# A change to a kernel

A Trainium2 kernel in raw Bass. Each change is traced through the code before it is run; then its result is given, and at the end why.

## The inputs

From the reference program:

~~~python
D_MODEL = 1024
BATCH = 1
SEQ = 512
DEPTH = 1
CHUNK = 64
Q_BLOCK = 128
HEAD_DIM = 64
N_HEADS_SB = 8
N_HEADS_FOX = 8
D_SB = N_HEADS_SB * HEAD_DIM
D_FOX = N_HEADS_FOX * HEAD_DIM
N_BRANCH = 2
IN_SIZES = (D_SB, D_SB, D_SB, D_SB,
            D_FOX, D_FOX, D_FOX, D_FOX,
            N_HEADS_FOX,
            N_BRANCH * D_MODEL)
D_IN = sum(IN_SIZES)
EPS = 1e-6
NEG_BIG = -1e30
N_MEM = 256
MIX_WIDTH = D_MODEL
DA_WIDTH = MIX_WIDTH // 2
CV_WIDTH = MIX_WIDTH - DA_WIDTH
DA_HEADS = 4
DA_VDIM = DA_WIDTH // DA_HEADS
DA_QKDIM = DA_VDIM // 2
ROT_DIM = DA_QKDIM // 4
ROPE_THETA = 500000.0
CV_KERNEL = 31
X_HEADS = 4
X_HEAD_DIM = D_MODEL // X_HEADS
D_FF = 2816
FFN_KERNEL = 3
Q_COLS = DA_HEADS * 2 * DA_QKDIM
K_COLS = DA_HEADS * 2 * DA_QKDIM
V_COLS = DA_HEADS * DA_VDIM
CV_COLS = 2 * CV_WIDTH
IN_COLS = Q_COLS + K_COLS + V_COLS + CV_COLS
_drawn_inputs = setup_inputs
def setup_inputs(seed=0):
    out = dict(first_inputs(seed))
    for name, value in second_inputs(seed + 1).items():
        if name != "x":
            out[name + "_2"] = value
    return out
def setup_inputs(seed=0):
    import zlib
    import numpy as np
    out = dict(_drawn_inputs(seed))
    spreads = {}
    factors = {'norm_g': 5.564,
     'b_gate': 8.0,
     'norm_mix_g_2': 3.1,
     'lam_q1_2': 8.0,
     'lam_k1_2': 2.839,
     'subln_g_2': 5.929,
     'cv_dw_b_2': 3.525,
     'cv_ln_g_2': 6.006,
     'cv_ln_b_2': 6.723,
     'norm_cross_g_2': 8.0,
     'norm_mem_g_2': 8.0,
     'norm_ffn_g_2': 3.988,
     'norm_final_g_2': 2.855}
    for name, (base, spread) in spreads.items():
        noise = np.random.default_rng([zlib.crc32(name.encode()), seed]).standard_normal(out[name].shape)
        drawn = base * np.exp(spread * noise) if base else spread * noise
        out[name] = __import__('jax').numpy.asarray(drawn.astype(out[name].dtype))
    for name, factor in factors.items():
        out[name] = (out[name] * factor).astype(out[name].dtype)
    return out
~~~

## The kernel

This version passes the check below. Parts that the changes do not touch are left out, as marked.

~~~python
from contextlib import ExitStack
import numpy as np
import concourse.bass as bass
from concourse import mybir
F32 = mybir.dt.float32
F32R = mybir.dt.float32r
BF16 = mybir.dt.bfloat16
I32 = mybir.dt.int32
ALU = mybir.AluOpType
ACT = mybir.ActivationFunctionType
AX_X = mybir.AxisListType.X
P = 128
T = 512
# ... lines 14 to 31 left out
N_R = 6
NCON = len(CONSTS) * 128 + 16
def constants():
    i = np.arange(128)
    c = {
        "ident": np.eye(128),
        "tri8": np.where(i[:, None] >= i[None, :], -8.0, 0.0),
        "m8": np.full((128, 128), -8.0),
        "o1024": np.full((128, 128), 2.0 ** -10),
        "o128": np.full((128, 128), 2.0 ** -7),
        "o512": np.full((128, 128), 2.0 ** -9),
        "triu": np.where(i[:, None] <= i[None, :], 1.0, 0.0),
        "one": np.ones((128, 128)),
    }
    rot = np.zeros((128, 128))
    for g in (0, 64):
        for j in range(8):
            rot[g + 8 + j, g + j] = 1.0
            rot[g + j, g + 8 + j] = 1.0
    c["rot"] = rot
    out = np.zeros((128, NCON), np.float32)
    for n, name in enumerate(CONSTS):
        o = n * 128 + (16 if n >= N_R else 0)
# ... lines 55 to 62 stand in the diff
        out[g + 8:g + 16, o + 8] = inv
    out[:, o + 9] = EPS
    return out
def masks():
    row, i = np.arange(128)[:, None], np.arange(128)[None, :]
    return np.concatenate([row == i, np.where(row >= i, NEG, 0.0), np.where(i > row, NEG, 0.0)], axis=1).astype(np.float32)
class Signal:
    def __init__(self, name, step=1):
        self.name, self.step, self.sem, self.n, self.value, self.counting = name, step, None, 0, {}, True
    def up(self, *key):
        self.n += self.step
        if self.counting:
            assert key not in self.value, (self.name, key)
            self.value[key] = self.n
        else:
            assert self.value[key] == self.n, (self.name, key)
        return self.sem, self.step
    def at(self, key):
        return self.value[key]
class Nothing:
    def then_inc(self, sem, n):
        return self
class Engine:
    def __init__(self, e=None):
        self.e, self.passed, self.none = e, {}, Nothing()
    def wait_ge(self, signal, *key):
        if self.e is None:
            return
        n = signal.at(key)
        if self.passed.get(signal.name, 0) < n:
            self.passed[signal.name] = n
            self.e.wait_ge(signal.sem, n)
    def mm(self, out, lhs, rhs, start, stop, skip=False):
        return self.none if self.e is None else self.e.matmul(out, lhs, rhs, start=start, stop=stop,
                                                              skip_group_check=skip)
    def turn(self, out, in_, ident):
        return self.none if self.e is None else self.e.transpose(out, in_, ident)
    def fn(self, out, in_, func, **kw):
        return self.none if self.e is None else self.e.activation(out, in_, func, **kw)
    def tt(self, out, a, b, op):
        return self.none if self.e is None else self.e.tensor_tensor(out, a, b, op)
# ... lines 104 to 109 left out
    def cp(self, out, in_):
        return self.none if self.e is None else self.e.tensor_copy(out, in_)
# ... lines 112 to 115 left out
    def zero(self, out):
        return self.none if self.e is None else self.e.memset(out, 0.0)
    def dma(self, out, in_):
        return self.none if self.e is None else self.e.dma_start(out, in_)
def f32(ap):
    return ap.bitcast(F32)
# ... lines 122 to 133 left out
def unit_order():
# ... lines 135 to 138 left out
    for c, br in ((2, "a"), (3, "a"), (0, "b")):
# ... lines 140 to 163 left out
    for g, (n0, n1) in enumerate(((0, 9), (9, 17), (17, 22))):
# ... lines 165 to 168 left out
PLACE = {u: j for j, u in enumerate(UNITS)}
# ... lines 170 to 178 left out
CO = N_R * 128
def build(nc, args):
    units, gate_w, par, con, msk, xin, memin, posin, lamin, out = args
    kept = nc.dram_tensor("kept", (16, P, T), F32, kind="Internal").ap()
    kept_m = nc.dram_tensor("kept_m", (2, P, KC * M), F32, kind="Internal").ap()
    off = [16512]
    def at(name, shape, dt, offset=None):
        nb = int(np.prod(shape[1:])) * (2 if dt == BF16 else 4)
        if offset is None:
            offset = off[0]
            off[0] += (nb + 31) // 32 * 32
        assert offset + nb <= 229344, (name, offset + nb)
        return nc.alloc_sbuf_tensor_at(name, list(shape), dt, offset=offset)
    w0 = off[0]
    RAW = [at(f"raw{i}", [P, U], F32) for i in range(RING)]
    WH = [at(f"wh{i}", [P, U], F32R) for i in range(RING)]
    WL = [at(f"wl{i}", [P, U], F32R) for i in range(RING)]
    h0 = off[0]
    HH = at("hh", [P, KC, T], F32R)
    HL = at("hl", [P, KC, T], F32R)
    KVT = at("kvt", [P, KC, T], F32, h0)
    MTh = at("mth", [P, KC, M], F32R, h0 + 16384)
    MTl = at("mtl", [P, KC, M], F32R, h0 + 24576)
    TM = [at(f"tm{i}", [P, T], F32) for i in range(7)]
    conr = at("conr", [P, CO + 8], F32R)
    con_raw = at("con_raw", [P, NCON - CO], F32)
    MK = at("mk", [P, 384], BF16)
    par_sb = at("par_sb", [P, NPAR], F32)
    sm = at("sm", [P, 96], F32)
    stat = at("stat", [P, 64], F32)
    nrm = at("nrm", [P, 96], F32)
    sq0 = off[0]
    GT = at("gt", [P, T], F32, sq0 + 2048)
    SQh = [at(f"sqh{i}", [P, T], F32R) for i in range(2)]
    SQl = [at(f"sql{i}", [P, T], F32R) for i in range(2)]
    GE = [at(f"ge{i}", [P, T], F32, sq0 + o) for i, o in enumerate((0, 4096, 6144))]
    base = off[0]
    X = at("x", [P, KC, T], F32)
    a1 = off[0]
    off[0] = base
    SPh = at("sph", [P, 1280], F32R)
    SPl = at("spl", [P, 1280], F32R)
    EWh = at("ewh", [P, 1280], F32R)
    EWl = at("ewl", [P, 1280], F32R)
    PTh = at("pth", [P, 4, T], F32R, base)
    PTl = at("ptl", [P, 4, T], F32R, base + 8192)
    VAh = at("vah", [P, 4, T], F32R)
    VAl = at("val", [P, 4, T], F32R)
    vb0 = off[0]
    VBh = at("vbh", [P, 4, T], F32R)
    VBl = at("vbl", [P, 4, T], F32R)
    MEMT = at("memt", [P, KC, M], F32, vb0)
    MEMl = at("meml", [P, KC, M], F32R, vb0)
    MSQ = at("msq", [P, KC, M], F32, vb0 + 8192)
    MEMh = at("memh", [P, KC, M], F32R, vb0 + 8192)
    MKR = at("mkr", [P, 384], F32, off[0])
    YAh = at("yah", [P, 4, T], F32R)
    yal0 = off[0]
    YAl = at("yal", [P, 4, T], F32R)
    MPh = at("mph", [P, M], F32R, yal0 + 4096)
    MPl = at("mpl", [P, M], F32R, yal0 + 5120)
    MAC = at("mac", [P, M], F32, yal0 + 6144)
    MRB = at("mrb", [P, M], F32, yal0 + 7168)
    qk0 = off[0]
    K2 = [[at(f"k2_{i}{x}", [P, T], F32R) for x in range(2)] for i in range(2)]
    Q2 = [[at(f"q2_{i}{x}", [P, T], F32R) for x in range(2)] for i in range(2)]
    QL0 = [[at(f"ql0_{i}{x}", [P, T], F32R) for x in range(2)] for i in range(2)]
    MG2h = at("mg2h", [P, 4, T], F32R, qk0)
# ... lines 247 to 253 stand in the diff
    o_ada += [h0 + 8192, h0 + 12288, h0 + 24576, h0 + 28672] + [a1 + 8192 + 4096 * x for x in range(3)] + [vb0 + 20480]
    ADA = [at(f"ada{j}", [P, U], F32, o) for j, o in enumerate(o_ada)]
    off[0] = a1
    RB = at("rb", [P, T], F32)
    b2 = off[0]
    CT = at("ct", [P, T], F32)
    STb = at("stb", [P, T], F32)
    cp0 = off[0]
    CPF = at("cpf", [P, 2, T + 30], F32)
    ac0 = off[0]
    off[0] += 4096
    cp1 = off[0]
    CPAh = at("cpah", [P, 2, T + 30], F32R)
    cp2 = off[0]
    CPAl = at("cpal", [P, 2, T + 30], F32R)
    o_ac, o_yc = (ac0, ac0 + 2048, cp1, cp1 + 2176), (cp0, cp0 + 2176, cp2, cp2 + 2176)
    AC = [at(f"ac{j}", [P, T], F32, o_ac[j]) for j in range(4)]
    LM = at("lm", [P, 384], F32, cp0 + 6912)
    v20 = off[0]
    V2h = at("v2h", [P, 4, T], F32R)
    V2l = at("v2l", [P, 4, T], F32R)
# ... lines 275 to 309 left out
    PS = [nc.alloc_psum_tensor(f"ps{i}", [P, T], F32) for i in range(8)]
# ... lines 311 to 318 left out
    l_kept = [sig(f"l_kept{i}", 16) for i in range(3)]
    l_mout, l_min, l_kv = ([sig(f"{n}{i}", 16) for i in range(2)] for n in ("l_mout", "l_min", "l_kv"))
    l_back = [sig(f"l_back{i}", 16) for i in range(6)]
    l_ada = [*l_back, *l_gate, *l_kept, *l_mout, *l_min, l_kv[0]]
# ... lines 323 to 328 left out
    s_vh, s_vl, s_qh, s_ql, s_kh, s_kl, s_sz = (
        sig(n) for n in ("s_vh", "s_vl", "s_qh", "s_ql", "s_kh", "s_kl", "s_sz"))
    s_z, s_relu, s_abs, s_exp, s_ln, s_sp, s_sph, s_spl = (
        sig(n) for n in ("s_z", "s_relu", "s_abs", "s_exp", "s_ln", "s_sp", "s_sph", "s_spl"))
    s_cum, s_ew, s_ewh, s_ewl, s_pv, s_gy, s_yh, s_yl = (
        sig(n) for n in ("s_cum", "s_ew", "s_ewh", "s_ewl", "s_pv", "s_gy", "s_yh", "s_yl"))
    s_fz, s_fd, s_fa, s_fp = sig("s_fz"), sig("s_fd"), sig("s_fa"), sig("s_fp")
# ... lines 336 to 356 left out
    def con_r(name):
        o = CONSTS.index(name) * 128
        return conr[:, o:o + 128]
# ... lines 360 to 365 left out
    def ident(m):
        return con_f("ident").unsqueeze(1).to_broadcast([P, m, 128])
# ... lines 368 to 370 left out
    def tensor_program(pe):
# ... lines 372 to 415 left out
        def spread(norm, b, cols=None, of=None, m=4):
# ... lines 417 to 419 left out
            for n in range(m):
                last = pe.mm(PS[b][:, 128 * n:128 * n + 128], cols[:, n:n + 1].to_broadcast([P, 128]), con_f("ident"),
                             n == 0, n == m - 1, skip=True)
            last.then_inc(*s_spread.up(norm))
        def mask(b, c0, m0, *key):
            pe.mm(PS[b][:, c0:c0 + 128], MK[:, 0:128], MK[:, m0:m0 + 128], False, True).then_inc(*s_z.up(*key))
# ... lines 426 to 460 left out
        def vproj(br, nm, gen, between=None):
            for u in range(4):
# ... lines 463 to 465 left out
                for t in v_rows(br):
# ... lines 467 to 479 left out
                    if u == 3 and t != v_rows(br)[3]:
                        last.then_inc(*s_pv.up(br, "v", t))
# ... lines 482 to 484 left out
        def qkz(br, c, what, part):
            b = qkz_bank(br, c, what)
            hhalf("1", (br + what, c), part, b)
            if part:
                bank[b] = (s_sz, (br, c)) if what == "z" else ({"q": s_ql, "k": s_kl}[what], (br, c, 1))
# ... lines 490 to 510 left out
        def qk_a(h):
# ... lines 512 to 514 left out
            pe.wait_ge(s_fz, "low")
            pe.wait_ge(s_mk, 0)
            for i in (3, 2, 1, 0):
                b, n, k2 = 2 + i, T - 128 * i, K2[p][x][:, i * 128:(i + 1) * 128]
                take(b)
                pe.mm(PS[b][:, 0:n], k2, Q2[p][x][:, i * 128:T], True, False)
                pe.mm(PS[b][:, 0:n], k2, QL0[p][x][:, i * 128:T], False, False)
# ... lines 522 to 536 left out
        def pv_a(h):
# ... lines 538 to 549 left out
            last.then_inc(*s_pv.up("a", h))
            bank[b] = (s_gy, ("a", h))
        def forget(u):
# ... lines 553 to 555 left out
            if u == 2:
                pe.wait_ge(s_fd, "log")
# ... lines 558 to 560 left out
            if u == 3:
                pe.wait_ge(s_fd, "turned")
# ... lines 563 to 567 left out
                bank[1] = (s_fd, ("f",))
# ... lines 569 to 588 left out
            if h == 0:
                gate(0, 0)
                qk_a(1)
                gate(0, 1)
                pv_a(0)
                qkz(br, c, "k", 0)
                continue
            beside_a(br, c, h // 2, h % 2 == 0)
            if h < 7:
                qk_a(h + 1)
            if h % 2 == 0:
                gate(h, 0)
                pv_a(h)
                gate(h, 1)
                qkz(br, c, "k", 0)
                continue
            pv_a(h)
            beside_b(br, c, h // 2, False)
        vproj("b", "bv", "1", forget)
        def qk_b(h):
            c, p, x = h // 2, (h // 2) % 2, h % 2
# ... lines 610 to 621 stand in the diff
            take(b)
            for j in range(nj):
                last = pe.turn(PS[b][:, 128 * j:128 * j + 128], t[:, 128 * j:128 * j + 128], con_f("ident"))
            last.then_inc(*s_turn.up(*key))
            bank[b] = (s_ptl, key)
        def turn_b(h):
            for i in (3, 2, 1, 0):
                pe.wait_ge(s_pn, "b", h, i)
                turn(2 + i, i + 1, TM[3 - i], "b", h, i)
        def pv_b(h):
            c, b = h // 2, 6 + h % 2
            take(b)
            for i in (3, 2, 1, 0):
                pe.wait_ge(s_ptl, "b", h, i)
            for j in range(4):
                vh, vl = (x[:, j, c * 128:(c + 1) * 128] for x in (VBh, VBl))
                pe.wait_ge(s_vl, "b", j)
                pe.mm(PS[b][:, 128 * j:T], vh, PTh[:, j, 128 * j:T], j == 0, False)
                pe.mm(PS[b][:, 128 * j:T], vh, PTl[:, j, 128 * j:T], False, False)
                last = pe.mm(PS[b][:, 128 * j:T], vl, PTh[:, j, 128 * j:T], False, j == 3)
            last.then_inc(*s_pv.up("b", h))
# ... lines 643 to 691 left out
        def out_proj(nm, gen, banks, xh, xl, hs, ls, following, lead=0, end=None, both=False):
            def add(f):
# ... lines 694 to 696 left out
                for x, g in enumerate((gen, gen + "2")):
# ... lines 698 to 771 left out
        def qk_d(n):
# ... lines 773 to 779 left out
            for x, (q, k) in enumerate(((DQh, DKh), (DQh, DKl), (DQl, DKh))):
                for c in range(2):
                    r = HALVES[c][0]
# ... lines 783 to 789 left out
        def pv_d(s):
# ... lines 791 to 801 left out
            last.then_inc(*s_pv.up("d", s))
# ... lines 803 to 937 left out
        def qk_c(h):
            p = h % 2
            for i in range(4):
# ... lines 941 to 950 left out
                last.then_inc(*s_z.up("c", h, i))
# ... lines 952 to 956 left out
        def pv_c(h):
            p = h % 2
            for g in range(2):
# ... lines 960 to 969 left out
                last.then_inc(*s_pv.up("c", h, g))
# ... lines 971 to 992 left out
        def up(f, b):
            hproj("f", ("up", f), b)
            bank[b] = (s_cb, (f,))
# ... lines 996 to 1035 left out
        def last_spread(y):
# ... lines 1037 to 1039 left out
            for n in (2 * y, 2 * y + 1):
                last = pe.mm(PS[b][:, 128 * n:128 * n + 128], ncol("o")[:, n:n + 1].to_broadcast([P, 128]),
# ... lines 1042 to 1048 left out
        for g, (n0, n1) in enumerate(((0, 9), (9, 17), (17, 22))):
# ... lines 1050 to 1093 left out
        c, br = h // 2 + 1, "a"
# ... lines 1095 to 1097 left out
    def qkz_bank(br, c, what):
        return {"q": 0, "k": 1, "z": 7}[what] if (br, c) == ("a", 0) else {"q": 0, "k": 0, "z": 1}[what]
    def q_scale(br):
        return 0.125 if br in ("b", "dq") else 1.0
# ... lines 1102 to 1107 left out
    HALVES = ((slice(0, 64), slice(64, 128)), (slice(64, 128), slice(0, 64)))
# ... lines 1109 to 1116 left out
    def scalar_program(act):
        def hi(name):
# ... lines 1119 to 1124 left out
            act.fn(WH[j % RING][:, :], RAW[j % RING][:, :], ACT.Copy).then_inc(*s_wh.up(name))
# ... lines 1126 to 1145 left out
        for k in range(KC):
            act.wait_ge(s_modc, k // 4)
            act.wait_ge(s_ht, "1", k)
            act.fn(HH[:, k, :], TM[(3 + k) % 7][:, :], ACT.Identity, bias=sm[:, k:k + 1]).then_inc(*s_hh.up("1", k))
# ... lines 1150 to 1155 left out
        def vproj(br, nm, dh):
            for u in range(4):
                if u == 3:
                    for t in v_rows(br):
                        if br == "b":
                            act.wait_ge(l_mout[t // 2], 0)
                        if t != v_rows(br)[3]:
                            act.wait_ge(s_pv, br, "v", t)
                        else:
                            act.wait_ge(s_unit, (nm, 3))
                        if br == "d":
                            act.wait_ge(s_root, "m2", "cols")
                            act.fn(dh[:, t, :], PS[2 + t][:, :], ACT.Copy,
                                   scale=sm[:, 64 + t:65 + t]).then_inc(*s_vh.up(br, t))
                        else:
                            act.fn(dh[:, t, :], PS[2 + t][:, :], ACT.Copy).then_inc(*s_vh.up(br, t))
                if nm != "av" or u >= 2:
                    refill((nm, u))
        def qk_high(br, c, what, heads=(0, 1)):
            p = c % 2
            act.wait_ge(s_unit, (br + what, c))
            if before_q(br, c):
                act.wait_ge(s_z, *before_q(br, c))
# ... lines 1179 to 1184 stand in the diff
                    act.fn(Q2[p][x][own, :], b[own, :], ACT.Copy, scale=q_scale(br))
                    act.fn(Q2[p][x][other, :], b[own, :], ACT.Copy, scale=q_scale(br)).then_inc(*s_qh.up(br, c, x))
            if 1 in heads:
                refill((br + what, c))
        def z_gate(br, c):
            act.wait_ge(s_unit, (br + "z", c))
            if br == "a" and c < 2:
                act.wait_ge(s_hl, "1", 7)
            else:
                act.wait_ge(s_yl, *before_z(br, c))
            act.fn(SZ[c % 2][:, :], PS[qkz_bank(br, c, "z")][:, :], ACT.Silu).then_inc(*s_sz.up(br, c))
            if (br, c) != ("a", 0):
                refill((br + "z", c))
        def gate(n):
            act.wait_ge(s_unit, gate_unit(n))
            if n >= 3:
                act.wait_ge(l_kept[n % 3], n - 3)
            act.fn(GE[n % 3][:, :], PS[1 - n % 2][:, :], ACT.Identity,
                   bias=pcol("b_gate", gate_unit(n)[1])).then_inc(*s_gl.up(n))
            refill(gate_unit(n))
        def qk_a(h):
            for i in (3, 2, 1, 0):
                s1, _ = sb_pair(h, i)
                act.wait_ge(s_abs, h, i)
                act.fn(s1, s1, ACT.Exp, scale=0.125).then_inc(*s_exp.up(h, i))
            for i in (3, 2, 1, 0):
                s1, _ = sb_pair(h, i)
                act.wait_ge(s_exp, h, i)
                act.fn(s1, s1, ACT.Ln, bias=1.0).then_inc(*s_ln.up(h, i))
        def cum_a(h):
            act.wait_ge(s_hl, "1", 7)
            for i in (3, 2, 1, 0):
                n = T - 128 * i
                if i == 3 and h:
                    act.wait_ge(s_ewl, h - 1, 0)
                if i == 2:
                    act.wait_ge(s_sp, h, 1)
                if i == 1:
                    act.wait_ge(s_spl, h, 1)
                if i == 0:
                    act.wait_ge(s_sp, h, 2)
                act.wait_ge(s_cum, h, i)
# ... lines 1227 to 1235 left out
        qk_high("a", 0, "k")
        z_gate("a", 0)
        qk_a(0)
        for h in range(8):
            br, c = z_step(h)
            cum_a(h)
            qk_high(br, c, "qk"[h % 2], (1,) if h % 2 else (0, 1))
            if h == 0:
                refill(("az", 0))
            if h < 7:
                qk_a(h + 1)
            if h % 2:
                z_gate(br, c)
            gate(h)
            if h < 4:
                act.wait_ge(s_mx, 2 * h + 1)
                act.fn(MEMh[:, 2 * h:2 * h + 2, :], MEMT[:, 2 * h:2 * h + 2, :], ACT.Copy).then_inc(*s_mxh.up(h))
        refill(("f", 0))
        act.wait_ge(s_fd, "logit")
        act.fn(TM[0][0:8, :], TM[1][0:8, :], ACT.Abs).then_inc(*s_fa.up("abs"))
        act.wait_ge(s_fa, "abs")
# ... lines 1257 to 1262 stand in the diff
                n, k = 128 * (i + 1), 4 * h + 3 - i
                if h:
                    act.wait_ge(s_turn, "b", h - 1, i)
                else:
                    act.wait_ge(s_fd, "ft")
                act.wait_ge(s_bias, "b", h, i)
                act.fn(TM[3 - i][:, 0:n], PS[2 + i][:, 0:n], ACT.Exp, bias=scol(k, 1),
                       accum_out=scol(k, 2)).then_inc(*s_pe.up("b", h, i))
            for i in (3, 2, 1, 0):
                n, k = 128 * (i + 1), 4 * h + 3 - i
                act.wait_ge(s_rc, "b", h, i)
                act.fn(TM[3 - i][:, 0:n], TM[3 - i][:, 0:n], ACT.Copy, scale=scol(k, 3)).then_inc(*s_pn.up("b", h, i))
        def turn_b(h):
            for i in (3, 2, 1, 0):
                if h:
                    act.wait_ge(s_pv, "b", h - 1)
                else:
                    act.wait_ge(s_pv, "a", 7)
                act.wait_ge(s_turn, "b", h, i)
                act.fn(PTh[:, 0:i + 1, 128 * i:128 * i + 128],
                       PS[2 + i][:, 0:128 * (i + 1)].rearrange("p (j t) -> p j t", j=i + 1),
                       ACT.Copy).then_inc(*s_pth.up("b", h, i))
# ... lines 1285 to 1302 left out
        def residual(gen, f, gain, t, before):
            act.wait_ge(s_x, gen, f)
            act.wait_ge(s_unit, before)
            act.fn(HH[:, f, :], X[:, f, :], ACT.Copy, scale=gain).then_inc(*s_hh.up(gen, f))
# ... lines 1307 to 1344 left out
        def conv_out(x):
            j = 2 + x // 8
            if x % 8 == 7:
                act.wait_ge(s_unit, ("cw", j, 3))
                act.fn(AC[j][:, :], PS[1][:, :], ACT.Identity, bias=pcol("cv_dw_b_2", j)).then_inc(*s_ac.up(j))
        def dproj(h, step):
# ... lines 1351 to 1354 left out
            if nm == "dk":
                act.wait_ge(l_rot, h, 3)
                act.fn(RTh[:, :], PS[b][:, :], ACT.Copy).then_inc(*s_rh.up(nm, h))
# ... lines 1358 to 1362 left out
            act.fn(RX[:, :], PS[b][:, :], ACT.Copy).then_inc(*s_rh.up(nm, h))
# ... lines 1364 to 1369 left out
            for x, o in enumerate((0, 8, 64, 72)):
                act.dma(RS[o:o + 8, :], RX[o ^ 8:(o ^ 8) + 8, :]).then_inc(*l_rot.up(h, x))
# ... lines 1372 to 1383 left out
        def join_d(n):
            m, t1 = 128 * (n % 4 + 1), TM[3 + n % 2]
            act.wait_ge(s_rc, "d", n, 0)
            act.fn(t1[:, 0:m], t1[:, 0:m], ACT.Copy, scale=scol(2 * n, 3)).then_inc(*s_pn.up("d", n))
        def turn_d(n):
            i, o = n % 4, 128 * (n % 2)
            if n >= 2:
                act.wait_ge(s_pv, "d", n // 2 - 1)
            act.wait_ge(s_turn, "d", n)
            act.fn(ATh[:, 0:i + 1, o:o + 128], PS[6][:, 0:128 * (i + 1)].rearrange("p (j t) -> p j t", j=i + 1),
                   ACT.Copy).then_inc(*s_pth.up("d", n))
        def pv_d(s):
            h, q = s // 2, s % 2
            act.wait_ge(s_xn, 7)
            act.wait_ge(s_pv, "d", s)
            act.fn(YF[:, h, 256 * q:256 * q + 256], PS[7][:, 0:256], ACT.Copy).then_inc(*s_yf.up(s))
# ... lines 1400 to 1405 left out
        def kv(p):
            act.wait_ge(s_unit, kv_units(p)[1])
            act.wait_ge(s_unit, ("dk", 3))
            act.fn(KVT[:, p, :], PS[1][:, :], ACT.Copy).then_inc(*s_kv.up(p))
# ... lines 1410 to 1473 left out
        def k_high(h):
            if h >= 2:
                act.wait_ge(s_z, "c", h - 2, 3)
            act.fn(CKh[h % 2][:, :, :], KV[:, h, :].rearrange("p (g m) -> p g m", g=2), ACT.Copy).then_inc(*s_ckh.up(h))
        def v_high(h):
            if h >= 2:
                act.wait_ge(s_pv, "c", h - 2, 1)
            else:
                act.wait_ge(s_unit, ("wo2", 7))
            act.fn(CVh[h % 2][:, :, :], KV[:, 4 + h, :].rearrange("p (g m) -> p g m", g=2),
                   ACT.Copy).then_inc(*s_cvh.up(h))
# ... lines 1485 to 1510 left out
        def turn_c(h):
            for i in range(4):
                if h:
                    act.wait_ge(s_pv, "c", h - 1, 1)
                act.wait_ge(s_turn, "c", h, i)
                act.fn(CPh[:, :, 128 * i:128 * i + 128], PS[2 + i][:, 0:256].rearrange("p (j t) -> p j t", j=2),
                       ACT.Copy).then_inc(*s_pth.up("c", h, i))
        def pv_c(h):
            for g in range(2):
                act.wait_ge(s_cql, 2 * h + g)
                act.wait_ge(s_pv, "c", h, g)
                act.fn(Oh[:, 2 * h + g, :], PS[6 + g][:, :], ACT.Copy).then_inc(*s_oh.up(2 * h + g))
# ... lines 1523 to 1546 left out
        def conv(f, n, t):
# ... lines 1548 to 1553 left out
            act.fn(t[:, :], CB[(2 * n + (f >= 22)) % 4][:, 2:2 + T], ACT.Copy,
# ... lines 1555 to 1557 left out
        for g, (n0, n1) in enumerate(((0, 9), (9, 17), (17, 22))):
# ... lines 1559 to 1597 left out
    def vector_program(dve):
        def split_low(l, src, h, key, s_l):
            dve.tt(l, src, f32(h), ALU.subtract).then_inc(*s_l.up(*key))
# ... lines 1601 to 1606 left out
        def cols_out(norm, b, key):
            dve.wait_ge(s_sum, *key)
            dve.cp(ncol(norm), PS[b][:, 0:4]).then_inc(*s_root.up(norm, "col"))
# ... lines 1610 to 1612 left out
        def spread_out(norm, b, d, n=T):
            dve.wait_ge(s_spread, norm)
            dve.cp(d, PS[b][:, 0:n]).then_inc(*s_root.up(norm, "out"))
        def parts_of(key, t, p):
            dve.cp(SQh[p][:, :], t).then_inc(*s_sqhd.up(*key))
            dve.wait_ge(s_sqhd, *key)
            dve.tt(SQl[p][:, :], t, f32(SQh[p][:, :]), ALU.subtract).then_inc(*s_sqld.up(*key))
# ... lines 1620 to 1660 left out
        def low_row(k):
# ... lines 1662 to 1664 left out
            dve.stt(HL[:, k, :], TM[(3 + k) % 7][:, :], sm[:, k:k + 1], f32(HH[:, k, :]), ALU.add,
                    ALU.subtract).then_inc(*s_hl.up("1", k))
# ... lines 1667 to 1693 left out
        row(5)
        for k in range(4, KC):
            low_row(k)
            if k < 6:
                row(k + 2)
        dve.wait_ge(l_cont, 0)
        dve.cp(conr[:, :], CONT[:, :]).then_inc(*s_conr.up(0))
        dve.wait_ge(l_msk, 0)
        dve.cp(MK[:, :], MKR[:, :]).then_inc(*s_mk.up(0))
        def v_low(br, dh, dl):
            for t in v_rows(br):
                dve.wait_ge(s_vh, br, t)
                if br == "d":
                    dve.stt(dl[:, t, :], PS[2 + t][:, :], sm[:, 64 + t:65 + t], f32(dh[:, t, :]), ALU.mult,
                            ALU.subtract).then_inc(*s_vl.up(br, t))
                else:
                    split_low(dl[:, t, :], PS[2 + t][:, :], dh[:, t, :], (br, t), s_vl)
        def qk_low(br, c, step, heads=(0, 1)):
            p = c % 2
            for x in heads:
                own, other = HALVES[x]
# ... lines 1715 to 1720 stand in the diff
                    dve.wait_ge(s_kh, br, c, x)
                    split_low(K2[p][x][other, :], PS[qkz_bank(br, c, "k")][own, :], K2[p][x][own, :], (br, c, x), s_kl)
        def gate_y(br, h, dh, dl):
            c, z = h // 2, SZ[(h // 2) % 2]
            r = 64 * (h % 2)
            dve.wait_ge(s_pv, br, h)
            dve.wait_ge(s_sz, br, c)
            dve.tt(z[r:r + 64, :], PS[6 + h % 2][r:r + 64, :], z[r:r + 64, :], ALU.mult).then_inc(*s_gy.up(br, h))
            if h % 2:
                dve.wait_ge(s_gy, br, h)
                if br == "b":
                    dve.wait_ge(s_pv, "a", 7)
                dve.cp(dh[:, c, :], z[:, :]).then_inc(*s_yh.up(br, c))
                dve.wait_ge(s_yh, br, c)
                dve.tt(dl[:, c, :], z[:, :], f32(dh[:, c, :]), ALU.subtract).then_inc(*s_yl.up(br, c))
        def qk_a(h):
            for i in (3, 2, 1, 0):
                n, (s1, s2) = T - 128 * i, sb_pair(h, i)
                dve.wait_ge(s_z, "a", h, i)
                dve.ts(s2, PS[2 + i][:, 0:n], 0.125, ALU.mult, 0.0, ALU.max).then_inc(*s_relu.up(h, i))
                dve.wait_ge(s_relu, h, i)
# ... lines 1742 to 1744 left out
            for i in (3, 2, 1, 0):
# ... lines 1746 to 1751 left out
                dve.cp(SPh[:, OFF[i]:OFF[i] + n], s2).then_inc(*s_sph.up(h, i))
                dve.wait_ge(s_sph, h, i)
                dve.tt(SPl[:, OFF[i]:OFF[i] + n], s2, f32(SPh[:, OFF[i]:OFF[i] + n]),
                       ALU.subtract).then_inc(*s_spl.up(h, i))
        def cum_a(h):
            for i in (3, 2, 1, 0):
                n, e = T - 128 * i, sb_tile(h, 9 - i)
                dve.wait_ge(s_ew, h, i)
                if h:
                    dve.wait_ge(s_pv, "a", h - 1)
                dve.cp(EWh[:, OFF[i]:OFF[i] + n], e[:, 0:n]).then_inc(*s_ewh.up(h, i))
                dve.wait_ge(s_ewh, h, i)
                dve.tt(EWl[:, OFF[i]:OFF[i] + n], e[:, 0:n], f32(EWh[:, OFF[i]:OFF[i] + n]),
                       ALU.subtract).then_inc(*s_ewl.up(h, i))
# ... lines 1766 to 1774 left out
        dve.red(MAC[:, :], MSQ[:, :, :].rearrange("p k m -> p m k"), ALU.add).then_inc(*s_mac.up(0))
        dve.wait_ge(s_mac, 0)
        dve.cp(MPh[:, :], MAC[:, :]).then_inc(*s_sqhd.up("mem"))
        dve.wait_ge(s_sqhd, "mem")
        split_low(MPl[:, :], MAC[:, :], MPh[:, :], ("mem",), s_sqld)
        v_low("a", VAh, VAl)
        root_cols("mem", 6, MAC, ("mem",), m=2)
        qk_low("a", 0, 1)
        root_inverse("mem", m=2)
        qk_low("a", 0, 3)
        spread_out("mem", 6, MRB[:, :], n=M)
        qk_a(0)
        for h in range(8):
            br, c = z_step(h)
            cum_a(h)
            if h < 7:
                qk_a(h + 1)
            else:
                pair_low(h)
            gate_y("a", h, YAh, YAl)
            for k in range(2 * h, 2 * h + 2 if h < 4 else 0):
                dve.wait_ge(s_root, "mem", "out")
                dve.stt(MEMT[:, k, :], MEMT[:, k, :], pcol("norm_mem_g_2", k), MRB[:, :], ALU.mult,
                        ALU.mult).then_inc(*s_mx.up(k))
        f0, f1 = TM[0][0:8, :], TM[1][0:8, :]
        dve.wait_ge(s_unit, ("f", 0))
        dve.ts(f1, PS[1][0:8, :], pcol("b_forget", 0, 8), ALU.add).then_inc(*s_fd.up("logit"))
        dve.wait_ge(s_fa, "abs")
        dve.wait_ge(s_fd, "logit")
        dve.ts(f1, f1, 0.0, ALU.min).then_inc(*s_fd.up("neg"))
        dve.wait_ge(s_fa, "ln")
        dve.wait_ge(s_fd, "neg")
        dve.tt(f1, f1, f0, ALU.subtract).then_inc(*s_fd.up("log"))
        dve.wait_ge(s_fp, "turn")
# ... lines 1809 to 1821 stand in the diff
        def share(key, k):
            dve.wait_ge(s_pe, *key)
            dve.recip(scol(k, 3), scol(k, 2)).then_inc(*s_rc.up(*key))
        def qk_b(h):
            for i in (3, 2, 1, 0):
                top(("b", h, i), 4 * h + 3 - i, 2 + i, 128 * (i + 1))
            for i in (3, 2, 1, 0):
                share(("b", h, i), 4 * h + 3 - i)
        def turn_b(h):
            for i in (3, 2, 1, 0):
                o = slice(128 * i, 128 * i + 128)
                dve.wait_ge(s_pth, "b", h, i)
                split_low(PTl[:, 0:i + 1, o], PS[2 + i][:, 0:128 * (i + 1)].rearrange("p (j t) -> p j t", j=i + 1),
                          PTh[:, 0:i + 1, o], ("b", h, i), s_ptl)
        def gate_add(k):
            for x in range(2):
                o, t = MA[:, T * x:T * x + T], gate_tile(k, x)
                dve.wait_ge(l_gate[x], k)
                key = (2, k) if x else (2, k, "half")
                if k == 0:
                    dve.wait_ge(s_pv, "a", 7)
                    dve.ts(o, t[:, :], pcol("c", k), ALU.mult).then_inc(*s_mod.up(*key))
# ... lines 1844 to 1857 left out
        dve.wait_ge(s_pv, "b", 7)
        mod_out(2, 6)
        for f in range(KC):
            t0, t1 = TM[2 * (f % 3)], TM[2 * (f % 3) + 1]
            for x, t in enumerate((t0, t1)):
# ... lines 1863 to 1869 left out
            dve.cp(mg((VBh, MG2h), f), t0[:, :]).then_inc(*s_mh.up(f))
        dve.tt(sm[:, 40:48], prow("final_g", 8), prow("norm_mix_g_2", 8), ALU.mult).then_inc(*s_fm.up(0))
        def tables(n):
            if n == 1:
                dve.wait_ge(l_pos, 0)
                dve.wait_ge(s_unit, ("ob", 3))
                dve.cp(STb[:, :], CT[:, :].bitcast(I32)).then_inc(*s_tab.up(0))
# ... lines 1877 to 1881 left out
                dve.ts(CT[:, :], CT[:, :], MAGIC, ALU.subtract).then_inc(*s_tab.up(3))
# ... lines 1883 to 1901 left out
            if n == 5:
                dve.wait_ge(s_taba, "e")
                dve.tt(sm[:, 30:31], sm[:, 29:30], sm[:, 28:29], ALU.subtract).then_inc(*s_tab.up("d"))
# ... lines 1905 to 1907 left out
        def rows_low(gen, f, gain):
            dve.wait_ge(s_hh, gen, f)
            dve.stt(HL[:, f, :], X[:, f, :], gain, f32(HH[:, f, :]), ALU.mult, ALU.subtract).then_inc(*s_hl.up(gen, f))
# ... lines 1911 to 1956 left out
        for j in range(4):
# ... lines 1958 to 1967 left out
            else:
                dve.tt(t1, t1, t2, ALU.mult).then_inc(*s_cp.up(j))
                dve.wait_ge(s_cp, j)
                dve.cp(CPAh[:, j - 2, 30:30 + T], t1).then_inc(*s_cph.up(j))
# ... lines 1972 to 1978 left out
        def dproj(h, step):
# ... lines 1980 to 1988 left out
            if step % 3 == 2:
# ... lines 1990 to 1999 left out
                if h >= 2:
                    dve.wait_ge(s_z, "d", 4 * h - 5, 1)
                dve.cp(dh[p][:, :], TM[6][:, :]).then_inc(*s_dh.up(nm, h))
# ... lines 2003 to 2029 left out
        def sub_high(h):
            dve.wait_ge(s_sub, h)
            dve.wait_ge(s_z, "d", 11, 1)
            dve.cp(YDh[:, h, :], YF[:, h, :]).then_inc(*s_ydh.up(h))
# ... lines 2034 to 2066 left out
        for n in range(16):
# ... lines 2068 to 2095 left out
            if n == 11:
                dve.wait_ge(s_sum, "ln")
                for j in range(4):
                    dve.tt(AC[j][:, :], PS[0][:, :], AC[j][:, :], ALU.subtract).then_inc(*s_lnd.up(j))
# ... lines 2100 to 2109 left out
        for j in range(4):
            dve.wait_ge(s_lna, j)
            dve.cp(YCh[j][:, :], AC[j][:, :]).then_inc(*s_ych.up(j))
# ... lines 2113 to 2136 left out
        def cq(f):
# ... lines 2138 to 2142 left out
            dve.cp(Oh[:, f, :], t).then_inc(*s_cqh.up(f))
# ... lines 2144 to 2208 left out
        for g, (n0, n1) in enumerate(((0, 9), (9, 17), (17, 22))):
            for n in range(n0, n1):
# ... lines 2211 to 2219 left out
                dve.cp(ZH[:, n % NZ, :], t2).then_inc(*s_zh.up(n))
# ... lines 2221 to 2266 left out
    def pool_program(pool):
        def low(name):
            j = PLACE[name]
            pool.wait_ge(l_raw[j % RING], j)
            if j >= N_ADA + RING:
                pool.wait_ge(s_unit, UNITS[j - RING])
            elif j >= N_ADA + 2:
                pool.wait_ge(s_mod, 0, j - N_ADA + 4)
                if j == N_ADA + 3:
                    pool.wait_ge(s_ada, 0)
            pool.wait_ge(s_wh, name)
            for o in range(0, U, 256):
                w = slice(o, o + 256)
                last = pool.tt(WL[j % RING][:, w], RAW[j % RING][:, w], f32(WH[j % RING][:, w]), ALU.subtract)
            last.then_inc(*s_wl.up(name))
        def refill(name):
            if PLACE[name] + RING < len(UNITS):
                low(UNITS[PLACE[name] + RING])
        def parts(l, src, h, key, s_l):
            pool.tt(l, src, f32(h), ALU.subtract).then_inc(*s_l.up(*key))
        for t in (*QL0[0], *QL0[1]):
            last = pool.zero(f32(t[:, :]))
        last.then_inc(*s_fz.up("low"))
        for j in range(N_ADA, N_ADA + RING):
# ... lines 2291 to 2297 stand in the diff
            refill(name)
            for h in range(4):
                if name == gate_unit(h):
                    pool.wait_ge(s_mxh, h)
                    parts(MEMl[:, 2 * h:2 * h + 2, :], MEMT[:, 2 * h:2 * h + 2, :], MEMh[:, 2 * h:2 * h + 2, :], (h,), s_mxl)
        for u in range(4):
            refill(("oa", u))
            refill(("ob", u))
            for f in (2 * u, 2 * u + 1):
                pool.wait_ge(s_mh, f)
                pool.wait_ge(s_pv, "b", 7)
                parts(mg((VBl, MG2l), f), TM[2 * (f % 3)][:, :], mg((VBh, MG2h), f), (f,), s_ml)
        for f in range(KC):
            refill(("wo", f))
        refill(("u", 0))
        refill(("u", 4))
        pool.wait_ge(s_unit, ("wo", 7))
        pool.zero(CPF[:, :, 0:30]).then_inc(*s_pad.up(0))
        pool.zero(f32(CPAh[:, :, 0:30])).then_inc(*s_pad.up(1))
        pool.zero(f32(CPAl[:, :, 0:30])).then_inc(*s_pad.up(2))
        pool.zero(RS[:, :]).then_inc(*s_pad.up(3))
# ... lines 2319 to 2337 left out
        for i in range(4):
            pool.zero(CB[i][:, 0:2]).then_inc(*s_cbz.up(i))
        for g, (n0, n1) in enumerate(((0, 9), (9, 17), (17, 22))):
# ... lines 2341 to 2349 left out
                refill(("down", g, f))
    def sync_program(sp):
        def raw(j):
            s = j % RING
            if j >= N_ADA + RING:
                sp.wait_ge(s_wh, UNITS[j - RING])
                sp.wait_ge(s_wl, UNITS[j - RING])
            sp.dma(RAW[s][:, :], units[j]).then_inc(*l_raw[s].up(j))
        def gate(k):
            for x in range(2):
                sp.wait_ge(s_pv, "a", 7)
                if k:
                    sp.wait_ge(s_mod, 2, k - 1)
                sp.dma(gate_tile(k, x)[:, :], gate_w[k, :, T * x:T * x + T]).then_inc(*l_gate[x].up(k))
        sp.dma(par_sb[:, :], par).then_inc(*l_par.up(0))
        sp.dma(X[:, 0:4, :], xin[:, 0:4, :]).then_inc(*l_x.up(0))
        sp.dma(con_raw[:, :], con[:, CO:NCON]).then_inc(*l_con.up(0))
        sp.dma(X[:, 4:8, :], xin[:, 4:8, :]).then_inc(*l_xb.up(0))
        for j in range(N_ADA):
            sp.dma(ADA[j][:, :], units[j]).then_inc(*l_ada[j].up("ada"))
            if j in (5, 7, 11, 13):
                raw(N_ADA + (5, 7, 11, 13).index(j))
        def keep(n):
            sp.wait_ge(s_gl, n)
            sp.dma(kept[n, :, :], GE[n % 3][:, :]).then_inc(*l_kept[n % 3].up(n))
        def back(n):
            sp.wait_ge(l_kept[n % 3], n)
            if n < 6:
                sp.wait_ge(s_turn, "b", 7, 0)
                sp.wait_ge(s_mod, 2, 7)
            else:
                sp.wait_ge(s_gs, n // 2 - 3)
                sp.wait_ge(s_ml, n // 2 - 3)
            sp.dma(TM[n % 6][:, :], kept[n, :, :]).then_inc(*l_back[n % 6].up(n))
        b0 = PLACE["bq", 1] + 2 * RING
        for j in range(N_ADA + RING, len(UNITS)):
            done = UNITS[j - 2 * RING] if j >= 2 * RING else None
            if done and done[0] == "g":
                keep(2 * (done[1] % 8) + done[1] // 8)
            for k, first in enumerate((0, 2, 5, 7, 10, 12, 14, 15)):
                if j == b0 + first:
                    gate(k)
            if j == PLACE["oa", 0] + RING + 3:
                for n in range(6):
                    back(n)
            if j == PLACE["oa", 0] + 2 * RING:
                sp.wait_ge(s_pv, "b", 7)
                sp.dma(X[:, :, :], xin).then_inc(*l_x2.up(0))
            for u in range(3):
# ... lines 2399 to 2401 left out
            if j == PLACE["wo", 0] + 2 * RING:
                sp.wait_ge(s_unit, ("ob", 3))
                sp.dma(CT[:, :].bitcast(I32), posin).then_inc(*l_pos.up(0))
                sp.dma(lam(0, 256), lamin).then_inc(*l_lam.up(0))
            if j == N_ADA + RING + 1:
                sp.dma(CONT[:, :], con[:, 0:CO + 8]).then_inc(*l_cont.up(0))
                sp.dma(MKR[:, :], msk).then_inc(*l_msk.up(0))
            if j == N_ADA + RING + 2:
                sp.dma(MEMT[:, :, :], memin).then_inc(*l_mem.up(0))
            if j == PLACE[gate_unit(5)] + 2 * RING:
                sp.wait_ge(s_mxl, 3)
                sp.dma(kept_m[0, :, :], f32(MEMh[:, :, :]).rearrange("p k m -> p (k m)")).then_inc(*l_mout[0].up(0))
                sp.dma(kept_m[1, :, :], f32(MEMl[:, :, :]).rearrange("p k m -> p (k m)")).then_inc(*l_mout[1].up(0))
            if j == PLACE["dk", 3] + 2 * RING:
                sp.wait_ge(s_unit, ("dk", 3))
                for x, t in enumerate((MTh, MTl)):
                    sp.wait_ge(l_mout[x], 0)
                    sp.dma(f32(t[:, :, :]).rearrange("p k m -> p (k m)"), kept_m[x, :, :]).then_inc(*l_min[x].up(0))
            if j == PLACE["cv", 3, 1] + 2 * RING:
                sp.wait_ge(s_pv, "d", 7)
                for x, (p0, p1) in enumerate(((0, 6), (6, 8))):
                    sp.wait_ge(s_kv, p1 - 1)
                    sp.dma(KV[:, p0:p1, :], KVT[:, p0:p1, :]).then_inc(*l_kv[x].up(0))
            raw(j)
        for y in range(2):
            t = slice(256 * y, 256 * y + 256)
            for f in range(KC):
                sp.wait_ge(s_xf, f, y)
                sp.dma(out[f * 128:(f + 1) * 128, t], X[:, f, t]).then_inc(*l_out.up(f, y))
        sp.wait_ge(l_out, 7, 1)
# ... lines 2432 to 2443 left out
def pack_units(order, w):
# ... lines 2445 to 2453 left out
    for n, u in enumerate(order):
# ... lines 2455 to 2479 left out
        elif k == "cw":
            b = np.zeros((128, U), np.float32)
            for i, x in enumerate(TAPS[u[2]]):
# ... lines 2483 to 2536 left out
~~~

## The check

Each version is built for the chip and then run in the instruction-level simulator with its race detector on. The run must end, and the outputs must be finite and agree with the reference within bounds. A version can fail by a data race, a semaphore race, a deadlock, NaN or inf, wrong values, a read of memory that it has not written, or a refusal by the build. The simulator fills memory that was never written with NaN and refuses most reads of bytes that still belong to an earlier tile.

## Change 1, to the kernel above

~~~diff
--- before.py
+++ after.py
@@ -55,8 +55,7 @@
         out[:, o:o + 128] = c[name]
     o = N_R * 128
     for h in range(8):
-        out[h, o + h] = 1.0
-        out[64 + h, o + h] = 1.0
+        out[h::32, o + h] = 1.0
     inv = np.power(np.float32(500000.0), -(np.arange(0, 16, 2, dtype=np.float32) / np.float32(16)))
     for g in (0, 64):
         out[g:g + 8, o + 8] = -inv
@@ -247,7 +246,7 @@
     MG2l = at("mg2l", [P, 4, T], F32R, qk0 + 8192)
     CONT = at("cont", [P, CO + 8], F32, qk0)
     SZ = [at(f"sz{i}", [P, T], F32) for i in range(2)]
-    FT = at("ft", [P, T], F32R)
+    KF = [at(f"kf{x}", [P, T], F32R, base + 16384 + 2048 * x) for x in range(2)]
     MA = at("ma", [P, U], F32, a1)
     MA2 = at("ma2", [P, U], F32, a1 + 4096)
     o_ada = [h0, h0 + 4096, h0 + 16384, h0 + 20480] + [w0 + 16384 * x + 4096 * y for x in (1, 2) for y in (2, 3)]
@@ -610,12 +609,13 @@
             pe.wait_ge(s_ql, "b", c, x)
             pe.wait_ge(s_kl, "b", c, x)
             pe.wait_ge(s_fd, "ft")
+            if c == 0:
+                pe.wait_ge(s_kh, "b", 0, x, "forget")
             for i in (3, 2, 1, 0):
                 b, n, w = 2 + i, 128 * (i + 1), slice(i * 128, (i + 1) * 128)
                 take(b)
                 pe.mm(PS[b][:, 0:n], Q2[p][x][:, w], K2[p][x][:, 0:n], True, False)
-                pe.mm(PS[b][:, 0:n], QL0[p][x][:, w], K2[p][x][:, 0:n], False, False)
-                pe.mm(PS[b][:, 0:n], conr[0:72, CO + h:CO + h + 1].to_broadcast([72, 128]), FT[0:72, 0:n], False, False)
+                pe.mm(PS[b][:, 0:n], QL0[p][x][:, w], KF[x][:, 0:n], False, False)
                 mask(b, 128 * i, 256, "b", h, i)
                 bank[b] = (s_pe, ("b", h, i))
         def turn(b, nj, t, *key):
@@ -1179,6 +1179,9 @@
             b = PS[qkz_bank(br, c, what)]
             for x in heads:
                 own, other = HALVES[x]
+                if what == "k" and br == "b" and c:
+                    act.wait_ge(s_z, "b", 2 * c - 2 + x, 0)
+                    act.fn(KF[x][own, :], b[own, :], ACT.Copy)
                 if what == "k":
                     act.fn(K2[p][x][own, :], b[own, :], ACT.Copy).then_inc(*s_kh.up(br, c, x))
                 else:
@@ -1257,6 +1260,11 @@
         act.fn(TM[0][0:8, :], TM[0][0:8, :], ACT.Exp, scale=-1.0).then_inc(*s_fa.up("exp"))
         act.wait_ge(s_fa, "exp")
         act.fn(TM[0][0:8, :], TM[0][0:8, :], ACT.Ln, bias=1.0).then_inc(*s_fa.up("ln"))
+        act.wait_ge(s_pv, "a", 7)
+        for x in range(2):
+            own = HALVES[x][0]
+            act.wait_ge(s_kh, "b", 0, x)
+            act.fn(KF[x][own, :], f32(K2[0][x][own, :]), ACT.Copy).then_inc(*s_kh.up("b", 0, x, "forget"))
         vproj("b", "bv", VBh)
         def qk_b(h):
             for i in (3, 2, 1, 0):
@@ -1715,6 +1723,8 @@
                 if step == 1:
                     dve.wait_ge(s_fz, "low")
                     dve.wait_ge(s_qh, br, c, x)
+                    if br == "b":
+                        dve.cp(QL0[p][x][other, :], f32(conr[other, CO + 2 * c + x:CO + 2 * c + x + 1]).to_broadcast([64, T]))
                     dve.stt(QL0[p][x][own, :], PS[qkz_bank(br, c, "q")][own, :], q_scale(br), f32(Q2[p][x][own, :]),
                             ALU.mult, ALU.subtract).then_inc(*s_ql.up(br, c, x))
                 if step == 3:
@@ -1809,13 +1819,15 @@
         dve.cp(TM[0][:, 0:32], PS[1][:, 0:32]).then_inc(*s_fd.up("turned"))
         dve.wait_ge(s_fp, "sum")
         dve.ts(f1, PS[1][0:8, :], -1.0, ALU.mult).then_inc(*s_fd.up("f"))
-        dve.wait_ge(s_fz, 0)
+        dve.wait_ge(s_pv, "a", 7)
         dve.wait_ge(s_fd, "f")
-        dve.cp(FT[0:8, :], f1).then_inc(*s_fd.up("fh"))
+        dve.cp(KF[0][64:72, :], f1)
+        dve.cp(KF[1][0:8, :], f1).then_inc(*s_fd.up("fh"))
         dve.wait_ge(s_fd, "fh")
-        dve.tt(f0, f1, f32(FT[0:8, :]), ALU.subtract).then_inc(*s_fd.up("fl"))
+        dve.tt(f0, f1, f32(KF[1][0:8, :]), ALU.subtract).then_inc(*s_fd.up("fl"))
         dve.wait_ge(s_fd, "fl")
-        dve.cp(FT[64:72, :], f0).then_inc(*s_fd.up("ft"))
+        dve.cp(KF[0][96:104, :], f0)
+        dve.cp(KF[1][32:40, :], f0).then_inc(*s_fd.up("ft"))
         def top(key, k, b, n):
             dve.wait_ge(s_z, *key)
             dve.red(scol(k, 1), PS[b][:, 0:n], ALU.max, negate=True).then_inc(*s_bias.up(*key))
@@ -2291,7 +2303,6 @@
             low(UNITS[j])
         for name in FIRST:
             refill(name)
-        pool.zero(f32(FT[:, :])).then_inc(*s_fz.up(0))
         for name in UNITS[N_ADA:PLACE["oa", 0]]:
             if name in FIRST:
                 continue
~~~

### Trace

1. The diff, hunk by hunk.
 - `constants()`: selector column `o + h` becomes ones at rows h, h+32, h+64, h+96 (`out[h::32, o + h]`), instead of h and 64+h.
 - Allocation: `FT` goes. `KF[x]`, [P, T] F32R, sits at `base + 16384 + 2048 * x`.
 - PE `qk_b`: a wait on `s_kh ("b",0,x,"forget")` when c is 0; the QL0 product now reads `KF[x]`; the 72-row forget product goes.
 - ACT `qk_high`: for br b, c ≥ 1, `KF[x][own]` is written before `K2`.
 - ACT before `vproj("b")`: `KF[x][own]` is copied from `K2[0][x]`, with the new key.
 - DVE `qk_low`: `QL0[p][x][other]` takes the selector, broadcast over T.
 - DVE forget block: f high goes to KF[0][64:72] and KF[1][0:8], f low to KF[0][96:104] and KF[1][32:40]; the wait on `s_fz 0` becomes `s_pv "a",7`.
 - Pool: the zeroing of FT and its `s_fz.up(0)` go.

2. Is the algebra right? x=0 has own 0:64 and other 64:128. Head h = 2c+x, say h=0: column CO+0 has ones at 64 and 96 inside other. KF[0] row 64 is f high of head 0, row 96 its low part. h=7, x=1, c=3: column CO+7 has ones at 7 and 39 inside 0:64; KF[1] row 7 is high, row 39 low. The own half gives q low times k high, as before. Each head receives f once at full precision.

3. What lies in the other rows, such as KF[0][72:96]? SPh, SPl, EWh, EWl take 5120 bytes each from base, so EWl covers base+15360 to 20480 and KF lies on its columns 256 to 1279. `cum_a` writes EWl for widths 128, 256, 384 and 512, a total of 1280 columns on all partitions. The stale values are finite residues, and their selector rows are 0. They are written bytes at that address, so no NaN follows. Those rows are never written under the name KF, though; the printed code does not settle whether that alone is refused.

4. Are the old EWl readers finished before KF is written? DVE waits `s_pv, "a", 7` before `dve.cp(KF[0][64:72, :], f1)`, and ACT waits the same before its copies. `pv_a(7)` is the last consumer of the weights of branch a. Closed on both engines.

5. New waits. `s_kh.up("b", 0, x, "forget")` is issued once per x after `act.wait_ge(s_kh, "b", 0, x)`, and PE waits for it in heads 0 and 1. For c ≥ 1 the KF copy stands before the K2 copy that carries `s_kh`; ScalarE is strict FIFO according to the Trainium skill (PSUM page), and `s_kl` comes after `s_kh`. The write itself waits `s_z, "b", 2c-2+x, 0`: c=1, x=0 waits for head 0, c=3, x=1 for head 5, in each case the last KF reader of that x. This closes ACT against PE.

6. QL0 other rows: DVE waits `s_fz "low"` and `s_qh`, and `s_qh` follows ACT's wait on `before_q`, whose body is left out. The own-half write beside it depends on the same condition. The copy takes a 64-partition SBUF input and starts in `other` on both sides, which is legal. Nothing printed rewrites QL0 for branch a after (b,0) has taken parity 0. The removed `s_fz 0` has one printed wait, removed as well.

7. Who else owns base+16384? X is [P, 8, 512] F32 at base: 8*512*4 = 16384 bytes, so `a1 = base + 16384`. The kept line reads `MA = at("ma", [P, U], F32, a1)`. `gate_add` indexes `MA[:, T * x:T * x + T]` for x = 0, 1, so MA covers at least bytes a1 to a1+4096. KF[0] is a1 to a1+2048, KF[1] a1+2048 to a1+4096. MA columns 0:512 are KF[0] and columns 512:1024 are KF[1], byte for byte. Before the change, EWl was dead there after head 7 of branch a; now KF has to live until `qk_b(7)`.

8. When is MA live? `gate_add(0)` waits `l_gate[x], 0` and `s_pv "a", 7`, then writes `o` with `dve.ts(o, t[:, :], pcol("c", k), ALU.mult)`. The later k are accumulated in left-out lines, and `mod_out(2, 6)` comes after `dve.wait_ge(s_pv, "b", 7)`. Could all the gate adds follow the last KF read? SP answers. `gate(k)` is issued at j = b0 + (0, 2, 5, 7, 10, 12, 14, 15), with b0 = PLACE["bq",1] + 2*RING, and waits `s_mod, 2, k - 1`, before `raw(j)` on the same queue.

9. RING is 4, from the ADA offsets that step 16384 through RAW, WH, WL. So b0 = bq1+8. `back(n)` at oa0+7 waits `s_mod 2,7`, which needs gate(7), at bq1+23, issued by then; hence oa0 ≥ bq1+16. The units from bq1 on therefore hold at least 16 units used before oa: nine q, k, z units for c = 1 to 3, with the rest apparently gate units. `raw(bq1+10)` stands behind gate(1), hence behind completion of `gate_add(0)`, and `raw(bq1+15)` behind gate(3), hence behind `gate_add(2)`. These late units still belong to branch b, where the c=3 projections or their neighbours lie. MA is thus being built while heads of b remain. The exact unit order is left out, but this queue order and the spaced list (0, 2, 5, ...) both put the adds inside the heads.

10. Does anything order MA with KF? For c = 1, 2, 3, ACT writes `KF[x][own]` after `s_unit` and `s_z "b", 2c-2+x, 0`; neither names `s_mod`. In its printed lines DVE's `gate_add` waits only for `l_gate` and, at k = 0, `s_pv "a",7`. PE's `qk_b` waits for `s_ql`, `s_kl`, `s_fd "ft"`, when c is 0 `s_kh ("b",0,x,"forget")`, and its banks, never for a gate add. Some accesses may be ordered by accident, since `take` waits for DVE's `s_ptl`. Even then the forget rows KF[0][64:72] and KF[1][0:8], written once, would be overwritten by the gate sums, and ACT's copy would overwrite MA's partial sums.

11. Weighing. Algebra, stale rows and the new keys hold. The fault is the shared address: DVE writes of MA against PE reads and ACT writes of KF during branch b, with no wait written for the pair. A race report is expected to come first, during the heads of b. If every pair happened to be ordered, KF's forget rows and MA's partial sums would still be overwritten. A refusal over KF rows never written under that name is less likely. The forecast is failure by a data race.

Verdict before the run: it fails with a data race (chance of passing: 5 in 100).

### Result

The version read memory that it had not written, or went out of bounds.

~~~text
RuntimeError: Attempt to read data for sbuf tensor kf0_127 (id: 84) accessed memory that's potentially conflicting with
  - ewl_92 (line 190, 
~~~

## Trying a fix

Step 3: `kf0_127` (id 84) is read where unwritten rows still belong to `ewl_92`; line 190 is that owner's, and the message then breaks off. Repair must zero both `other` halves and, by step 7, leave MA's bytes: FT's old slot plus VAl's last block, likely idle until `gate_y("b", 7)`.

~~~diff
--- before.py
+++ after.py
@@ -247,5 +247,5 @@
     CONT = at("cont", [P, CO + 8], F32, qk0)
     SZ = [at(f"sz{i}", [P, T], F32) for i in range(2)]
-    KF = [at(f"kf{x}", [P, T], F32R, base + 16384 + 2048 * x) for x in range(2)]
+    KF = [at(f"kf{x}", [P, T], F32R, (None, base + 34816)[x]) for x in range(2)]
     MA = at("ma", [P, U], F32, a1)
     MA2 = at("ma2", [P, U], F32, a1 + 4096)
@@ -1822,4 +1822,7 @@
         dve.wait_ge(s_pv, "a", 7)
         dve.wait_ge(s_fd, "f")
+        dve.zero(f32(KF[0][64:128, :]))
+        dve.zero(f32(KF[1][0:64, :])).then_inc(*s_fd.up("zero"))
+        dve.wait_ge(s_fd, "zero")
         dve.cp(KF[0][64:72, :], f1)
         dve.cp(KF[1][0:8, :], f1).then_inc(*s_fd.up("fh"))
~~~

Every row of both KF tiles is now written after `s_pv "a", 7`, and neither tile touches MA. KF[0] takes FT's 2048 bytes, so the top of the layout is unchanged. KF[1] ends at base+36864, where VAl ends; `gate_y` overwrites that block only after `s_pv "b", 7`. The risks are a left-out tile in that block and the wait on `s_z` in `qk_high` deadlocking in the left-out order of heads. Passing is likelier than not. Chance of passing: 70 in 100.

The patched version passed the check.

The patch moves both `KF` tiles and zeroes both halves at once, so the pass does not show which of the two ended the refusal over `ewl_92`. At the new addresses the zeroing is needed: `KF[1]` again lies on an earlier tile, `VAl`, and no printed line writes the slot of `KF[0]` before. Together they cure the reported fault. No run tested the zeroing or the move alone, and the patched version was not run on a chip. "Must zero both `other` halves" asks too much: 48 of each 64 rows lacked a write. "`gate_y` overwrites that block only after `s_pv "b", 7`" guesses at left-out calls. KF no longer reuses EWl's dead bytes.

## Why change 1 failed

The check's own rule decides: most reads of bytes that still belong to an earlier tile are refused, whatever the bytes hold. Before the change, `pool.zero(f32(FT[:, :]))` wrote every row under FT's name; the change deleted it.

For this fault only the checker objects. The stale values are finite residues of `cum_a`, and their rows in `QL0` are zero, so they add nothing. At the change's own addresses the zeroing would therefore only quiet the check. The overlap with MA is a separate matter.

The trace in hindsight. Step 3 found the bytes and an example of the rows, then stopped at "the printed code does not settle whether that alone is refused". The stated check settles it. "They are written bytes at that address, so no NaN follows" answered a different question.

Step 6 accounted for the deleted zeroing of FT by counting its wait and never asked which rows it had initialised. Step 11 then counted the stale rows among the parts that "hold", which is false under this check, and ranked this refusal below a race that needed a gate add. Its "A race report is expected to come first" was wrong: the run stopped at the refusal, and the shared address with `MA` is not the fault that it reported.

The overlap of `KF` with `MA` in step 7 is correct by address, and the queue arithmetic of steps 8 and 9 recounts correctly. Step 9's placing of the c=3 projections beside those adds is a guess, and no run reported the race. The patched version does not have that overlap: `KF[0]` takes FT's old slot and `KF[1]` the last 2048 bytes of `VAl`.

To carry over. When an operand moves to a new tile, list every row and column that its readers take and the earlier write under the new name that covers it. A zero in the other operand of a matmul excuses neither bytes of an earlier tile nor bytes never written, which the simulator fills with NaN.
